# A change to a kernel

A Trainium2 kernel in Tile. Each change is traced through the code before it is run; then its result is given, and at the end why.

## The inputs

From the reference program:

~~~python
D_MODEL = 2048
BATCH = 1
SEQ = 1024
DEPTH = 1
HEAD_DIM = 128
N_Q_HEADS = 8
N_KV_HEADS = 2
GQA_GROUP = N_Q_HEADS // N_KV_HEADS
ATTN_WIDTH = N_Q_HEADS * HEAD_DIM
KV_WIDTH = N_KV_HEADS * HEAD_DIM
WINDOW = 128
BLOCK = 128
SPAN = BLOCK + 2 * WINDOW
N_BUCKETS = 32
MAX_DISTANCE = 128
POOL_SIZES = (2, 4, 8, 16)
N_POOL_GROUPS = len(POOL_SIZES)
POOL_WIDTH = D_MODEL // 2
POOL_GROUP_WIDTH = POOL_WIDTH // N_POOL_GROUPS
SPLIT_WIDTHS = (ATTN_WIDTH, KV_WIDTH, KV_WIDTH, ATTN_WIDTH, POOL_WIDTH, POOL_WIDTH)
SPLIT_POINTS = tuple(int(s) for s in np.cumsum(SPLIT_WIDTHS)[:-1])
IN_WIDTH = int(sum(SPLIT_WIDTHS))
N_BRANCHES = 2
EPS = 1e-6
NEG_INF = -1e30
kernel_name = "hybrid_swa_pool_gated_encoder"
_drawn_inputs = setup_inputs
def setup_inputs(seed: int = 0) -> dict:
    key = jax.random.key(seed)
    ks = jax.random.split(key, 18)
    D = D_MODEL
    nrm = lambda k, shape, s: jax.random.normal(k, shape, jnp.float32) * s
    return {
        "x": nrm(ks[0], (BATCH, SEQ, D), 1.0),
        "c": nrm(ks[1], (BATCH, D), 1.0),
        "rel_bias_table": nrm(ks[2], (N_BUCKETS, N_Q_HEADS), 0.5),
        "w_ada": nrm(ks[3], (DEPTH, D, 3 * D), 0.1 * D ** -0.5),
        "b_ada": nrm(ks[4], (DEPTH, 3 * D), 0.02),
        "pre_norm_g": 1.0 + nrm(ks[5], (DEPTH, D), 0.05),
        "post_norm_g": 1.0 + nrm(ks[6], (DEPTH, D), 0.05),
        "w_in": nrm(ks[7], (DEPTH, D, IN_WIDTH), D ** -0.5),
        "attn_sink": nrm(ks[8], (DEPTH, N_Q_HEADS), 0.5),
        "w_pool_group": nrm(ks[9], (DEPTH, N_POOL_GROUPS, POOL_GROUP_WIDTH, POOL_GROUP_WIDTH),
                            POOL_GROUP_WIDTH ** -0.5),
        "pool_scale": 1.0 + nrm(ks[10], (DEPTH, POOL_WIDTH), 0.1),
        "w_branch_attn": nrm(ks[11], (DEPTH, ATTN_WIDTH, D), ATTN_WIDTH ** -0.5),
        "w_branch_pool": nrm(ks[12], (DEPTH, POOL_WIDTH, D), POOL_WIDTH ** -0.5),
        "w_merge": nrm(ks[13], (DEPTH, D, N_BRANCHES * D), D ** -0.5),
        "b_merge": nrm(ks[14], (DEPTH, N_BRANCHES * D), 0.02),
        "w_out": nrm(ks[15], (DEPTH, D, D), D ** -0.5),
    }
def setup_inputs(seed=0):
    import zlib
    import numpy as np
    out = dict(_drawn_inputs(seed))
    spreads = {}
    factors = {'rel_bias_table': 8.0,
     'b_ada': 2.788,
     'pre_norm_g': 8.0,
     'post_norm_g': 8.0,
     'attn_sink': 8.0,
     'pool_scale': 8.0,
     'w_branch_attn': 5.722,
     'b_merge': 37.48}
    for name, (base, spread) in spreads.items():
        noise = np.random.default_rng([zlib.crc32(name.encode()), seed]).standard_normal(out[name].shape)
        drawn = base * np.exp(spread * noise) if base else spread * noise
        out[name] = __import__('jax').numpy.asarray(drawn.astype(out[name].dtype))
    for name, factor in factors.items():
        out[name] = (out[name] * factor).astype(out[name].dtype)
    return out
~~~

## The kernel

This version passes the check below. Parts that the changes do not touch are left out, as marked.

~~~python
import math
from collections import deque
from contextlib import ExitStack
import numpy as np
import concourse.bass as bass
import concourse.tile as tile
from concourse import mybir
from concourse.masks import make_identity
from concourse._compat import with_exitstack
F32 = mybir.dt.float32
F32R = mybir.dt.float32r
AF = mybir.ActivationFunctionType
# ... lines 13 to 15 left out
DRAM = bass.MemoryType.DRAM
P = 128
S = 1024
D = 2048
KT = D // P
# ... lines 21 to 25 left out
NB = S // P
# ... lines 27 to 29 left out
COL_Q, COL_K, COL_V, COL_GA, COL_U, COL_GP = 0, 1024, 1280, 1536, 2560, 3584
HALF = KT // 2
SEEDED = ("z0", "z1")
MOVING = ("B11", "T3", "T2", "B21", "T4", "T1", "B22")
@with_exitstack
def encoder_layer(ctx: ExitStack, tc: tile.TileContext, x, c, table, w_ada, b_ada, pre_g,
# ... lines 36 to 40 left out
    w_ada, w_in, w_pg, w_ba, w_bp, w_merge, w_out = (
        w[0] for w in (w_ada, w_in, w_pg, w_ba, w_bp, w_merge, w_out))
    def pool(name, bufs=1, **kw):
        return tc.tile_pool(name=name, bufs=bufs, reuse_waits="tile", **kw)
    const = ctx.enter_context(pool("const"))
    big = ctx.enter_context(pool("big", 56))
    wp = ctx.enter_context(pool("wpool"))
    dram = ctx.enter_context(tc.tile_pool(name="dram", bufs=1, space=DRAM))
    psum = ctx.enter_context(tc.tile_pool(name="psum", bufs=4, space=PSUM))
    cnt, pairs_, last_mm, last_lo = [0], [0], [None], [None]
    def uid(s):
        cnt[0] += 1
        return f"{s}_{cnt[0]}"
    def bank(tag, name="b"):
        return psum.tile([P, 512], F32, tag=tag, name=uid(name), bufs=1 if tag in SEEDED else 2)
    def slot(name, dt=F32R, shape=(P, 512)):
        return big.tile(list(shape), dt, tag="big", name=uid(name))
# ... lines 58 to 62 left out
    def placed(f):
        with ExitStack() as order:
            for ins in (last_mm[0], last_lo[0]):
                order.enter_context(tc.issue_after(ins.ins))
            f()
    def add(o, a, b, eng=None):
        (eng or nc.vector).tensor_tensor(o, a, b, ALU.add)
    def sub(o, a, b, eng=None):
        (eng or nc.vector).tensor_tensor(o, a, b, ALU.subtract)
    load = nc.sync.dma_start
    store = nc.sync.dma_start
    side_load = side_store = nc.gpsimd.dma_start
    ident = const.tile([P, P], F32, name="ident")
    make_identity(nc, ident)
    ones = const.tile([P, 1], F32, name="ones")
    nc.vector.memset(ones, 1.0)
    eps_t = const.tile([P, 1], F32, name="eps_t")
    nc.vector.memset(eps_t, EPS)
    sink_t = const.tile([P, NH], F32, name="sink_t")
    cols = const.tile([P, 104], F32, name="cols")
    sc = const.tile([P, KT], F32, name="sc")
    modc = const.tile([P, 2, KT], F32, name="modc")
    rstd = const.tile([P, NB], F32, name="rstd")
    NIN = 4608
    KS = 4
    RAMP = 6
    bias_d = dram.tile([NH, P * LINE], F32, name="bias_d")
    line_d = dram.tile([NH, LINE], F32, name="line_d")
    part_d = dram.tile([NIN + 2 * D, S], F32, name="part_d")
    ramp_d = [dram.tile([256, S], F32, name=f"ramp_d{i}") for i in range(RAMP)]
    proj_d = dram.tile([NIN + 2 * D, S], F32, name="proj_d")
    ya_d = dram.tile([NH * P, S], F32, name="ya_d")
    yp_d = dram.tile([NH * P, S], F32, name="yp_d")
    mp_d = dram.tile([D, S], F32, name="mp_d")
    po_d = dram.tile([S, D], F32, name="po_d")
    m_d = dram.tile([D, S], F32, name="m_d")
# ... lines 99 to 105 stand in the diff
        op[name][j] = (hi, lo)
    def new_op(n=4):
        return {m: [None] * n for m in MOVING}
    def pre_op(j, h1, h2, tmp):
        sub(h1[j][1], h1[j][1], h1[j][0])
        t2 = tmp()
        sub(t2, h2[j][1], h1[j][1])
        return t2
    def fill_op(op, js, h1, h2, t2):
        for j in js:
            put(op, "B11", j, h1[j][0])
            sub(h1[j][0], t2[j], h1[j][0])
        for j in js:
            put(op, "T3", j, h1[j][0])
        for j in js:
            put(op, "T2", j, t2[j])
        for j in js:
            put(op, "B21", j, h2[j][0])
            sub(h2[j][0], h2[j][0], t2[j])
        for name, src in (("T4", lambda j: h2[j][0]), ("T1", lambda j: h1[j][1]),
                          ("B22", lambda j: h2[j][1])):
            for j in js:
# ... lines 128 to 130 left out
    def load_raws(w, n0, row0, js):
        nj = len(js)
        r0 = row0 + ktile(0, js[0]) * P
        rows = w[r0:r0 + 2 * nj * P, n0:n0 + 256].rearrange("(j k p) n -> k p j n", k=2, p=P)
        if nj == 2:
            r = wp.tile([P, 2, 2, 256], F32, tag="raw", name=uid("raw"), bufs=4)
            halves = [r[:, 0], r[:, 1]]
        else:
            halves = [wp.tile([P, 4, 256], F32, tag="raw", name=uid("raw"), bufs=4) for _ in range(2)]
        for kh in range(2):
            load(halves[kh], rows[kh])
        return [[h[:, :, nt * P:(nt + 1) * P] for h in halves] for nt in range(2)]
    def load_parts(ev, part):
        parts = {}
        for blk in ("22", "21", "11", "12"):
            parts[blk] = ev.tile([P, 512], F32, tag="ev", name=uid("part"))
            load(parts[blk], part(blk))
# ... lines 148 to 154 stand in the diff
            hi = wp.tile([P, nj, P], F32R, tag="whi", name=uid("whi"), bufs=4)
            lo = wp.tile([P, nj, P], F32R, tag="wlo", name=uid("wlo"), bufs=4)
            last_lo[0] = split(hi, lo, src)
            return hi, lo
        def product(wts, mov, ps, fresh=False):
            hi, lo = wts
            for n, (w_, m_) in enumerate(((hi, 0), (hi, 1), (lo, 0))):
                for i, j in enumerate(js):
                    last_mm[0] = nc.tensor.matmul(ps, w_[:, i], op[mov][j][m_],
                                                  start=fresh and i == 0 and n == 0,
                                                  stop=i == nj - 1 and n == 2, skip_group_check=True)
        def new(name):
            return evs[0].tile([P, 512], F32, tag="ev", name=uid(name))
        def read(name, blk, ps):
            t = new(name)
            if part is None or name == "u2":
                nc.scalar.activation(t, ps, AF.Copy)
                ps = t
            if part is not None:
                add(t, ps, parts[blk])
            return t
        def result(blk, ps):
            if part is None:
                finish(blk, ps, None, new("c"))
            else:
                finish(blk, ps, parts[blk], parts[blk])
        pairs_[0] += 1
        bx, bz, bv = bank("mm", "X"), bank(SEEDED[pairs_[0] % 2], "Z"), bank("mm", "V")
        product(prep(a11), "B11", bx, True)
        nc.scalar.activation(bz, bx, AF.Copy)
        yield
        s3 = wp.tile([P, nj, P], F32, tag="ws", name=uid("ws"))
        sub(s3, a11, a21)
        product(prep(s3), "T3", bv, True)
# ... lines 189 to 192 left out
        product(prep(a11), "T2", bz)
        u2 = read("u2", "21", bz)
        yield
        product(prep(a12), "B21", bx)
        result("11", bx)
        sub(a12, a12, a11)
        yield
        def t4():
            product(prep(a22), "T4", bv)
            finish("21", bv, u2, u2)
        def t1():
            product(prep(a21), "T1", bz)
            u4 = new("u4")
            nc.scalar.activation(u4, bz, AF.Copy)
            add(p7, p7, u4)
# ... lines 208 to 211 left out
        product(prep(a12), "B22", bz)
        result("12", bz)
        yield
    def block(d, n0):
        def at(blk):
            r0 = n0 + (P if blk[0] == "2" else 0)
            s0 = 512 if blk[1] == "2" else 0
            return d[r0:r0 + P, s0:s0 + 512]
        return at
    def to_dram(dst):
        def finish(blk, ps, addend, res):
            if ps is not None and addend is None:
                nc.scalar.activation(res, ps, AF.Copy)
            elif ps is not None:
# ... lines 226 to 236 stand in the diff
            else:
# ... lines 238 to 243 stand in the diff
                placed(side.popleft())
        late.append(gen)
    def weight_of(n0):
        return (w_in, n0) if n0 < NIN else (w_merge, n0 - NIN)
    mid = ExitStack()
    xa2 = mid.enter_context(pool("xa2"))
    ramp = ExitStack()
    rp = ramp.enter_context(pool("ramp"))
    ev_ctx = ExitStack()
    evs[0] = ev = ev_ctx.enter_context(pool("ev1", 9, side="right"))
    early = ExitStack()
    ep = early.enter_context(pool("early", side="right"))
    rows = ev.tile([P, 512], F32, tag="ev", name="rows")[0:104, 0:P]
    for r0, src in ((0, c[0]), (16, b_ada[0, 0:D]), (32, b_ada[0, D:2 * D]),
# ... lines 258 to 261 left out
    nsink_t = const.tile([P, NH], F32, name="nsink_t")
    nc.vector.tensor_scalar(nsink_t, sink_t, -1.0, None, op0=ALU.mult)
    pr = bank("at")
    nc.tensor.transpose(pr[:, 0:104], rows, ident[0:104, 0:104])
    nc.vector.tensor_copy(cols, pr[:, 0:104])
    nc.scalar.activation(sc, cols[:, 0:16], AF.Silu)
    scz = xa2.tile([P, KT, 32], F32, name="scz")
    nc.vector.memset(scz, 0.0)
    nc.vector.tensor_copy(scz[:, :, 0], sc)
    XT = [rp.tile([P, HALF, 512], F32, name=f"XT{s}") for s in range(2)]
    xts = {}
    def fetch_rows_of_x(s):
        for si in range(4 * s, 4 * s + 4):
            for q in range(4):
                xts[si, q] = slot("xt", F32)
                load(xts[si, q], x[si * P:(si + 1) * P, q * 512:(q + 1) * 512])
    junk = [bank("at", "junk") for _ in range(2)]
    def norm_rows(si):
        ssq = ep.tile([P, 8], F32, tag="ssq", name=f"ssq{si}", bufs=4)
        for q in range(4):
            xt = xts[si, q]
# ... lines 283 to 290 left out
        for q in range(2):
            xt = xts[si, q]
# ... lines 293 to 296 left out
            pt = bank(("mm", SEEDED[si % 2])[q], "XT1")
# ... lines 298 to 321 left out
    def ada_slots(m, queue):
        tiles = []
        for kc in range(KT):
            tiles.append(slot("ada", F32, (P, 2, 256)))
            queue(tiles[kc], w_ada[kc * P:(kc + 1) * P, 0:2 * D].rearrange("p (g n) -> p g n", g=2)
                  [:, :, m * 256:(m + 1) * 256])
        return tiles
    def modulation(m, tiles):
        pv = []
# ... lines 331 to 346 left out
    def modulation_steps(m):
        st_ = {}
        def step(kc):
# ... lines 350 to 355 left out
            at = xa.tile([P, 2, 512], F32, tag="xa", name=uid("ada"))
# ... lines 357 to 371 left out
    ORDER = ([COL_K, COL_V] + [b + i * 256 for i in range(4) for b in (COL_Q, COL_GA)]
# ... lines 373 to 380 left out
    def fill_steps(j):
# ... lines 382 to 384 left out
        def begin():
# ... lines 386 to 389 left out
            put(op, "B11", j, b11)
        def sums():
            t2.append(rp.tile([P, 512], F32, tag="tf", name=uid("tf"), bufs=2))
            sub(b12, b12, b11)
            sub(t2[0], b22, b12)
            sub(b11, t2[0], b11)
        def fourth():
            put(op, "B21", j, b21)
            sub(b21, b21, t2[0])
        return [begin, sums, lambda: put(op, "T3", j, b11), lambda: put(op, "T2", j, t2[0]), fourth,
                lambda: put(op, "T4", j, b21), lambda: put(op, "T1", j, b12), lambda: put(op, "B22", j, b22)]
    def all_of(steps):
        for s_ in steps:
            s_()
    fetch_rows_of_x(0)
    fetch_rows_of_x(1)
    ada = [ada_slots(0, load)]
    raws = [load_raws(*weight_of(ORDER[0]), 0, (0, 1))]
    for si in range(NB):
        norm_rows(si)
    early.close()
    claim((0,))
# ... lines 412 to 431 stand in the diff
        ahead = jj * RAMP + i + 3
# ... lines 433 to 439 stand in the diff
                  if i == RAMP - 1 else None)
    assert not side
    ramp.close()
    pev = ramp.enter_context(pool("rampev", 6))
    for i in range(RAMP):
        ramp_pair(1, i, parts[i], (3, lambda i=i: parts.update({i + 1: load_parts(pev, block(ramp_d[i + 1], 0))}))
                  if i < RAMP - 1 else None)
    flush()
    ramp.close()
    xa = mid.enter_context(pool("xa", 5))
    i = RAMP
    def pass1(n, side, every=(0, 2, 4, 6), then=None):
        nonlocal i
        for m in range(n):
            w, n0 = weight_of(ORDER[i])
            run(strassen(w, n0, 0, range(4), op, to_dram(block(part_d, ORDER[i]))),
                side, every, None, then if m == n - 1 else None)
            i += 1
    gate_ctx = ExitStack()
    gp = gate_ctx.enter_context(pool("gatep"))
    gacc = gp.tile([P, D], F32, name="gacc")
    def gate_step(kc, q):
        qs = slice(q * 1024, (q + 1) * 1024)
        at = xa.tile([P, 1024], F32, tag="xa", name=uid("gada"))
        side_load(at, w_ada[kc * P:(kc + 1) * P, 2 * D + q * 1024:2 * D + (q + 1) * 1024])
        if kc == 0:
            nc.vector.tensor_scalar(gacc[:, qs], at, sc[:, 0:1], None, op0=ALU.mult)
        else:
            nc.vector.scalar_tensor_tensor(gacc[:, qs], at, sc[:, kc:kc + 1], gacc[:, qs],
                                           op0=ALU.mult, op1=ALU.add)
    tab = gp.tile([33, NH], F32, name="tab")
    def bias_lines():
        nc.gpsimd.memset(tab, 1.0)
        side_load(tab[0:32, :], table)
        oh = ev.tile([P, 512], F32, tag="ev", name="oh")[0:33, :]
        side_load(oh, onehot)
        pb = bank("sc")
        nc.tensor.matmul(pb[0:NH, :], tab, oh, start=True, stop=True)
        bl = ev.tile([P, 512], F32, tag="ev", name="bl")[0:NH, :]
        nc.scalar.activation(bl, pb[0:NH, :], AF.Copy)
# ... lines 480 to 501 stand in the diff
        t = [[tile_() for _ in range(2)] for _ in range(2)]
        for k in range(2):
            for h_ in range(2):
                side_load(t[k][h_], w_out[r0 + k * P:r0 + (k + 1) * P, h_ * 1024 + n0:h_ * 1024 + n0 + 512])
        def sums():
            (a11, a21), (a12, a22) = t
            sub(a21, a11, a21)
            sub(a22, a22, a21)
            add(a11, a11, a22)
            sub(a12, a12, a22)
            for n, s_ in enumerate((a11, a21, a12, a22)):
                side_store(ws_d[q][j * P:(j + 1) * P, n * 512:(n + 1) * 512], s_)
        return sums
    def with_sums(steps, first, stride, ns, tile_):
        got = {}
        def begin(f, n):
            got[n] = weight_sums(n, tile_)
            f()
        def end(f, n):
            f()
            got.pop(n)()
        for i_, n in enumerate(ns):
            a, b = first + i_ * stride, first + i_ * stride + 3
            steps[a] = lambda f=steps[a], n=n: begin(f, n)
            steps[b] = lambda f=steps[b], n=n: end(f, n)
        return steps
    steps = [s_ for m in (2, 3) for s_ in modulation_steps(m)]
    steps += [lambda kc=kc, q=q: gate_step(kc, q) for q in range(2) for kc in range(KT)]
    def in_ring():
        if not halves:
            t = xa.tile([P, 2, 512], F32, tag="xa", name=uid("wsum"))
            halves.extend([t[:, 0], t[:, 1]])
# ... lines 534 to 541 stand in the diff
    mid.close()
    ev_ctx.close()
    ev_ctx = ExitStack()
    evs[0] = ev = ev_ctx.enter_context(pool("ev1b", 6, side="right"))
    mid = ExitStack()
    sp = mid.enter_context(pool("src"))
# ... lines 548 to 554 stand in the diff
        side_load(xt, x[si * P:(si + 1) * P, c0:c0 + 512])
        nc.scalar.activation(xt, xt, AF.Copy, scale=rstd[:, si:si + 1])
        return xt
    def turn_x(si, q, xt):
        pt = bank("sc")
        for j in range(4):
            nc.tensor.transpose(pt[:, j * P:(j + 1) * P], xt[:, j * P:(j + 1) * P], ident)
        nc.scalar.activation(H[si // 4][:, 4 * q:4 * q + 4, (si % 4) * P:(si % 4 + 1) * P],
                             pt.rearrange("p (k t) -> p k t", k=4), AF.Copy)
    held = {}
# ... lines 565 to 575 stand in the diff
        t2[j] = pre_op(j, h1, h2, x_tile)
    side.extend(lambda j=j: pre(j) for j in range(4))
    def put_all(o, name, h1, h2, t2):
        for j in range(4):
            src = {"B11": h1[j][0], "T3": h1[j][0], "T2": t2[j], "B21": h2[j][0], "T4": h2[j][0],
                   "T1": h1[j][1], "B22": h2[j][1]}[name]
            put(o, name, j, src)
            if name == "B11":
                sub(h1[j][0], t2[j], h1[j][0])
            elif name == "B21":
                sub(h2[j][0], h2[j][0], t2[j])
    def refill(*h):
        o = new_op()
        part_of = lambda *names: [lambda n=n: put_all(o, n, *h) for n in names]
        return o, {4: part_of("B11")}, part_of("T3", "T2"), {0: part_of("B21"), 1: part_of("T4"),
                                                             3: part_of("T1"), 5: part_of("B22")}
    op2, ahead, before, among = refill(h1, h2, t2)
    pass1(PAIRS - i, side, (0, 1, 3, 4, 6), ahead)
# ... lines 594 to 597 left out
    side = deque()
    def next_pair(every=(0, 1, 3, 4, 6), then=None):
        n = ORDER[pidx[0]]
        w, n0 = weight_of(n)
        run(strassen(w, n0, HALF * P, range(4), op, to_dram(block(proj_d, n)),
                     block(part_d, n)), side, every, None, then)
        pidx[0] += 1
    next_pair(then=among)
    mid.close()
    for _ in range(3):
        next_pair()
    with pool("attn") as ap:
        kv = {}
        def take_kv(kvh, what, halves=(0, 1)):
            if 0 in halves:
                kv[what] = tuple(ap.tile([P, S], F32R, tag=what + n, name=uid(what)) for n in ("hi", "lo"))
            hi, lo = kv[what]
            col = (COL_K if what == "k" else COL_V) + kvh * P
            for s in halves:
                sl = slice(s * 512, (s + 1) * 512)
# ... lines 618 to 625 left out
        qraw, q, bt, g, pr, pv = {}, {}, {}, {}, {}, {}
        LAG_T, LAG_V = 1, 2
        UNITS = [(hp, j) for hp in range(NH // 2) for j in range(NB)]
# ... lines 629 to 637 left out
        def split_q(e):
            hi = ap.tile([P, 512], F32R, tag=f"qhi{e}", name=uid("qhi"))
# ... lines 640 to 653 left out
        def scores(u, e):
# ... lines 655 to 666 left out
            nc.vector.tensor_tensor_reduce(out=p, in0=sps, in1=bt[e][:, off:off + n * P],
                                           scale=-1.0, scalar=nsink_t[:, h:h + 1], op0=ALU.add,
# ... lines 669 to 675 left out
        def turn(u, e):
            _, n = blk(UNITS[u][1])
            if e == 0:
                pv[u] = [ap.tile([P, 3, 2, P], F32R, tag=f"pp{i}", name=uid("pp")) for i in range(2)]
            p = pr.pop((u, e))
            pt = bank("at", "PT")
# ... lines 682 to 684 left out
        def values(u):
# ... lines 686 to 688 left out
            po = bank("at", "PV")[:, 0:2 * P]
# ... lines 690 to 729 left out
    with pool("pool") as pp:
        pooled, sil = {}, {}
        def window(g, w, j):
# ... lines 733 to 752 left out
            hi = pp.tile([P, S], F32R, tag="phi", name=f"phi{i}", bufs=2)
# ... lines 754 to 757 left out
        def mix(g, j):
# ... lines 759 to 771 left out
            for s in range(2):
                sl = slice(s * 512, (s + 1) * 512)
                ps = bank("at")
                for k in range(2):
                    hi, lo = pooled[2 * g + k]
# ... lines 777 to 790 left out
    sp = ysrc.enter_context(pool("ysrc"))
    def y_steps(yd, store_to):
        def get(k, s):
            t = sp.tile([P, 512], F32, tag="y", name=uid("y"), bufs=16)
            load(t, yd[k * P:(k + 1) * P, s * 512:(s + 1) * 512])
            h1, h2, _ = store_to
# ... lines 797 to 811 left out
    evs[0] = ev = ev_ctx.enter_context(pool("ev3", 6, side="right"))
    for b, w in enumerate((w_ba, w_bp)):
# ... lines 814 to 832 left out
        def fetch_gate(i, blk, b=b):
            gt = ev.tile([P, 512], F32, tag="gt", name=uid("gt"), bufs=4)
# ... lines 835 to 839 left out
        for _ in range(4):
            fetch_gate(*wanted.popleft())
        for i in range(8):
            def finish(blk, ps, addend, res, gates=gates, i=i, b=b):
                gt = gates.pop((i, blk))
                if ps is not None and addend is None:
                    nc.vector.tensor_tensor(res, ps, gt, ALU.mult)
                else:
                    if ps is not None:
                        add(res, ps, addend)
                    nc.vector.tensor_tensor(res, res, gt, ALU.mult)
                if b == 0:
                    store(block(mp_d, i * 256)(blk), res)
                else:
# ... lines 854 to 856 left out
                    else:
                        dst = ev.tile([P, 512], F32, tag="pv", name=uid("pv"), bufs=2)
                    load(dst, block(mp_d, i * 256)(blk))
                    add(dst, dst, res)
                    if i >= KS:
                        store(block(m_d, i * 256)(blk), dst)
                    elif blk == "12":
                        merged_sums(i)
                if wanted:
                    fetch_gate(*wanted.popleft())
            if b == 1 and i == 7:
                side.extend([lambda: None] * 3)
                side.extend(lambda j=j: put(op_m, "B11", j, m_t[2 * j, 0]) for j in range(KS))
            run(strassen(w, i * 256, 0, range(4), op, finish), side,
                (0, 2, 4) if b == 0 else range(7))
        flush()
        assert not side
    def mslot(name, dt=F32, shape=(P, 512)):
        return mr.tile(list(shape), dt, tag="mraw", name=uid(name))
# ... lines 876 to 885 stand in the diff
            return
        q, name = queue.popleft()
        tiles = []
        for g in range(0, KS, 2):
            r = wp.tile([P, 2, 512], F32, tag="raw", name=uid("wr"), bufs=4)
            if name[0] == "a":
                r0, n0 = (q // 2 * 8 + 2 * g) * P, (int(name[1]) - 1) * 1024 + q % 2 * 512
                load(r, w_out[r0:r0 + 4 * P, n0:n0 + 512]
                     .rearrange("(j k p) n -> k p j n", k=2, p=P)[int(name[2]) - 1])
            else:
                c0 = SUMS.index(name) * 512
                load(r, ws_d[q][g * P:(g + 2) * P, c0:c0 + 512].rearrange("(j p) n -> p j n", p=P))
            tiles += [r[:, 0], r[:, 1]]
        loaded.append(tiles)
    def prep_wo():
        if not loaded:
# ... lines 902 to 908 stand in the diff
                lo = wp.tile([P, 512], F32R, tag="wlo", name=uid("wlo"), bufs=4)
            split(hi, lo, src)
            ws.append((hi, lo))
        ready.append(ws)
    def product(mov, banks, fresh, by_rows=False):
        ws = ready.popleft()
        load_wo()
        order = [(t, j) for t in range(4) for j in range(KS)] if by_rows else \
            [(t, j) for j in range(KS) for t in range(4)]
        for t, j in order:
            hi, lo = op[mov][j]
            wh, wl = ws[j]
            ts_ = slice(t * P, (t + 1) * P)
            for n, (m_, w_) in enumerate(((hi, wh), (hi, wl), (lo, wh))):
                nc.tensor.matmul(banks[t], m_[:, ts_], w_, start=fresh and j == 0 and n == 0,
                                 stop=j == KS - 1 and n == 2, skip_group_check=True)
        prep_wo()
    def four(tag, bufs=4):
        return [ev.tile([P, 512], F32, tag=tag, name=uid(tag), bufs=bufs) for _ in range(4)]
# ... lines 928 to 951 stand in the diff
        product("B21", bx, False)
# ... lines 953 to 959 stand in the diff
        product("T1", bx, True)
        summed("22", u3, bx)
        fetch_op(4)
        product("T4", bz, False)
        copied("21", bz)
        fetch_op(5)
        product("B22", bx, False)
        summed("12", u2, bx)
        fetch_op(6)
    def put_first(n):
        if n == 0:
            for j in range(KS):
                put(op, "B21", j, m_t[2 * j + 1, 0])
                sub(m_t[2 * j + 1, 0], m_t[2 * j + 1, 0], mt2[j])
        elif n < 5:
            name, k, s = (("T3", 0, 0), ("T1", 0, 1), ("T4", 1, 0), ("B22", 1, 1))[n - 1]
            for j in range(KS):
                put(op, name, j, m_t[2 * j + k, s])
    def later_sums(j):
        b = [[mslot("lm") for _ in range(2)] for _ in range(2)]
        t2 = mslot("lt")
        for k in range(2):
            for s in range(2):
                r0 = (8 + 2 * j + k) * P
                load(b[k][s], m_d[r0:r0 + P, s * 512:(s + 1) * 512])
        sub(b[0][1], b[0][1], b[0][0])
        sub(t2, b[1][1], b[0][1])
        sub(b[0][0], t2, b[0][0])
        sub(b[1][0], b[1][0], t2)
        for name, t in (("T1", b[0][1]), ("T2", t2), ("T3", b[0][0]), ("T4", b[1][0])):
            store(mt_d[name][j * P:(j + 1) * P, :], t)
    later_op = new_op(KS)
    def put_later(n):
        if n < 2:
# ... lines 994 to 1000 stand in the diff
                r0, s = (8 + 2 * j + int(name[1]) - 1) * P, int(name[2]) - 1
                load(t, m_d[r0:r0 + P, s * 512:(s + 1) * 512])
            put(later_op, name, j, t)
    def first_fetch(n):
        put_first(n)
        if n >= 5:
            later_sums(n - 5)
    def new_banks(q):
        sets = [[bank(g, "OUT") for g in SETS[(q + k) % 2]] for k in range(2)]
        return sets
    load_wo()
    load_wo()
    prep_wo()
# ... lines 1014 to 1135 stand in the diff
        'b_merge', 'w_out']
def _bucket_rows():
    rel = np.arange(LINE) - 255
    n = np.abs(rel)
    nf = np.maximum(n, 1).astype(np.float32)
    large = 8 + (np.log(nf / np.float32(8)) / np.float32(math.log(16.0)) * np.float32(8)).astype(np.int32)
    large = np.minimum(large, 15)
    bucket = np.where(rel > 0, 16, 0) + np.where(n < 8, n, large)
    rows = np.zeros((33, LINE), np.float32)
    ok = n <= 128
    rows[bucket[ok], np.arange(LINE)[ok]] = 1.0
    rows[32, ~ok] = NEG
    return rows
def kernel(**inputs):
# ... lines 1150 to 1154 left out
    for name, a in given:
        arrays[f"in_{name}_dram"] = a
        args.append(nc.dram_tensor(f"in_{name}_dram", a.shape, mybir.dt.from_np(a.dtype),
                                   kind="ExternalInput").ap())
    args.append(nc.dram_tensor("out_0_dram", (1, S, D), F32, kind="ExternalOutput").ap())
# ... lines 1160 to 1163 left out
~~~

## The check

Each version is built for the chip and then run in the instruction-level simulator with its race detector on. The run must end, and the outputs must be finite and agree with the reference within bounds. A version can fail by a data race, a semaphore race, a deadlock, NaN or inf, wrong values, a read of memory that it has not written, or a refusal by the build. The simulator fills memory that was never written with NaN and refuses most reads of bytes that still belong to an earlier tile. Tile gives a tile its slot at its first write; tiles of one tag take their slots in the order in which the code first writes them, while other ready work may be reordered; a deadlock over slots is found when the kernel is built.

## Change 1, to the kernel above

~~~diff
--- before.py
+++ after.py
@@ -99,7 +99,6 @@
     pg_d = dram.tile([1, D], F32, name="pg_d")
     ws_d = [dram.tile([KS * P, 4 * 512], F32, name=f"ws_d{q}") for q in range(4)]
     mt_d = {n: dram.tile([KS * P, 512], F32, name=f"mt_{n}") for n in ("T1", "T2", "T3", "T4")}
-    o_d = dram.tile([S, D // 2], F32, name="o_d")
     def put(op, name, j, src):
         hi, lo = op[name][j] or (slot(f"{name}h"), slot(f"{name}l"))
         split(hi, lo, src)
@@ -148,7 +147,7 @@
         return parts
     def strassen(w, n0, row0, js, op, finish, part=None, raws=None, swap=False):
         nj = len(js)
-        raws = raws or load_raws(w, n0, row0, js)
+        raws = raws or fetched.popleft()
         (a11, a12), (a21, a22) = raws
         parts = load_parts(evs[0], part) if callable(part) else part
         def prep(src):
@@ -226,11 +225,14 @@
                 add(res, ps, addend)
             store(dst(blk), res)
         return finish
-    late, evs = [], [None]
+    late, evs, fetched, wanted_w = [], [None], deque(), deque()
+    def fetch_weights():
+        if wanted_w:
+            fetched.append(load_raws(*wanted_w.popleft(), range(4)))
     def flush():
         if late:
             next(late.pop())
-    def run(gen, side=None, every=(0, 2, 4, 6), at=None, then=None):
+    def run(gen, side=None, every=(0, 2, 4, 6), at=None, then=None, ahead=True):
         for i in range(7):
             if i == 2:
                 flush()
@@ -238,6 +240,8 @@
                 next(gen)
             for f in (then or {}).get(i, ()):
                 f()
+            if i == 3 and ahead:
+                fetch_weights()
             if at and i == at[0]:
                 at[1]()
             if side and i in every:
@@ -412,20 +416,24 @@
     ada.append(ada_slots(1, load))
     claim((1,))
     raws += [load_raws(*weight_of(ORDER[i]), 0, (0, 1)) for i in (1, 2)]
-    ada += [ada_slots(m, side_load) for m in (2, 3)]
+    mark = const.tile([P, 1], F32, name="mark")
+    come = ada[1][KT - 3][:, 0, 0:1]
+    with tc.issue_after(nc.gpsimd.tensor_tensor(mark, come, come, ALU.add).ins):
+        ada += [ada_slots(m, side_load) for m in (2, 3)]
     for m in range(2):
         all_of(modulation(m, ada[m]))
+        if m == 1:
+            for tag in SEEDED * 5:
+                hi = op["B11"][0][0]
+                nc.tensor.matmul(bank(tag, "OPEN"), hi[:, 0:P], hi, start=True, stop=True)
         all_of(fill_steps(m))
     claim((2, 3))
     side = deque([lambda: None] * (7 * RAMP))
-    for m, g0, f0 in ((2, 4, 12), (3, 15, 27)):
+    for m, g0, f0 in ((2, 10, 14), (3, 19, 27)):
         for n, f in enumerate(modulation(m, ada[m])):
-            side[g0 + 2 * n] = f
+            side[g0 + (m - 1) * n] = f
         for n, f in enumerate(fill_steps(m)):
             side[f0 + 2 * n] = f
-    for tag in SEEDED:
-        hi = op["B11"][0][0]
-        nc.tensor.matmul(bank(tag, "OPEN"), hi[:, 0:P], hi, start=True, stop=True)
     def ramp_pair(jj, i, parts, at):
         w, n0 = weight_of(ORDER[i])
         dst = block(part_d, ORDER[i]) if jj else block(ramp_d[i], 0)
@@ -433,7 +441,10 @@
         if ahead < 2 * RAMP:
             raws.append(load_raws(*weight_of(ORDER[ahead % RAMP]), 0, ((0, 1), (2, 3))[ahead // RAMP]))
         run(strassen(w, n0, 0, (2 * jj, 2 * jj + 1), op, to_dram(dst), parts, raws[jj * RAMP + i]),
-            side, range(7), at)
+            side, range(7), at, ahead=jj * RAMP + i == 2 * RAMP - 1)
+    wanted_w.extend((*weight_of(n0), 0) for n0 in ORDER[RAMP:])
+    wanted_w.extend((*weight_of(n0), HALF * P) for n0 in ORDER)
+    wanted_w.extend((w, n * 256, 0) for w in (w_ba, w_bp) for n in range(8))
     parts = {}
     for i in range(RAMP):
         ramp_pair(0, i, None, (4, lambda: parts.update({0: load_parts(ev, block(ramp_d[0], 0))}))
@@ -480,22 +491,22 @@
         side_store(line_d, bl)
         side_store(bias_d.rearrange("h (p l) -> h p l", l=LINE),
               bass.AP(line_d.tensor, line_d.offset, [[LINE, NH], [0, P], [1, LINE]]))
-    gsum = {}
-    def gate_row(n):
-        if n < 8:
-            gsum[n] = bank("at")
-            nc.tensor.matmul(gsum[n][0:1, 0:256], ones, gacc[:, n * 256:(n + 1) * 256],
-                             start=True, stop=True)
-        n -= 1
-        if n < 0:
-            return
-        sl = slice(n * 256, (n + 1) * 256)
-        grow = gp.tile([1, 3, 256], F32, tag="grow", name=uid("grow"))
-        side_load(grow[:, 0, :], b_ada[0:1, 2 * D + n * 256:2 * D + (n + 1) * 256])
-        side_load(grow[:, 1, :], post_g[0:1, sl])
-        add(grow[:, 2, :], gsum.pop(n)[0:1, 0:256], grow[:, 0, :])
-        nc.vector.tensor_tensor(grow[:, 2, :], grow[:, 2, :], grow[:, 1, :], ALU.mult)
-        side_store(pg_d[:, sl], grow[:, 2, :])
+    grow = gp.tile([KT, 4, P], F32, name="grow")
+    gcol = gp.tile([P, KT], F32, name="gcol")
+    def gate_columns():
+        pg = bank("at")
+        for k in range(KT):
+            nc.tensor.matmul(pg[:, k:k + 1], gacc[:, k * P:(k + 1) * P], ones, start=True, stop=True)
+        nc.vector.tensor_copy(gcol, pg[:, 0:KT])
+    def gate_row():
+        pt = bank("at")
+        nc.tensor.transpose(pt[0:KT, 0:P], gcol, ident)
+        add(grow[:, 2], pt[0:KT, 0:P], grow[:, 0])
+        nc.vector.tensor_tensor(grow[:, 3], grow[:, 2], grow[:, 1], ALU.mult)
+        side_store(pg_d.rearrange("a (r p) -> (a r) p", p=P), grow[:, 3])
+    def fetch_gate_row():
+        side_load(grow[:, 0], b_ada[0, 2 * D:3 * D].rearrange("(r p) -> r p", p=P))
+        side_load(grow[:, 1], post_g[0].rearrange("(r p) -> r p", p=P))
     def weight_sums(n, tile_):
         q, j = n // 4, n % 4
         r0, n0 = (q // 2 * 8 + 2 * j) * P, q % 2 * 512
@@ -534,8 +545,8 @@
         return halves.popleft()
     halves = deque()
     side = deque(with_sums(steps, 14, 6, range(8), in_ring))
-    side.extend(lambda n=n: gate_row(n) for n in range(9))
-    side.insert(100, bias_lines)
+    side.extend((gate_columns, gate_row))
+    side.insert(9, lambda: (fetch_gate_row(), bias_lines()))
     pass1(-(-len(side) // 4), side)
     assert not side
     gate_ctx.close()
@@ -548,7 +559,9 @@
     H = [sp.tile([P, HALF, 512], F32, name=f"H{s}") for s in range(2)]
     h = {HALF + k: [H[s][:, k] for s in range(2)] for k in range(HALF)}
     def x_tile():
-        return sp.tile([P, 512], F32, tag="xt2", name=uid("xt"), bufs=8)
+        return sp.tile([P, 512], F32, tag="xt2", name=uid("xt"), bufs=4)
+    def sum_tile():
+        return sp.tile([P, 512], F32, tag="ws2", name=uid("wsum"), bufs=4)
     def fetch_x(si, q):
         xt = x_tile()
         c0 = 1024 + q * 512
@@ -565,11 +578,11 @@
     def x_step(n):
         if n < 2 * NB:
             held[n] = fetch_x(n // 2, n % 2)
-        if n >= 2:
-            turn_x((n - 2) // 2, n % 2, held.pop(n - 2))
-    steps = [lambda n=n: x_step(n) for n in range(2 * NB + 2)]
+        if n >= 3:
+            turn_x((n - 3) // 2, (n - 3) % 2, held.pop(n - 3))
+    steps = [lambda n=n: x_step(n) for n in range(2 * NB + 3)]
     steps += [lambda k=k, s=s: modulate((nc.scalar, nc.vector)[s], h[k][s], k) for k in h for s in range(2)]
-    side = deque(with_sums(steps, 2, 4, range(8, 16), x_tile))
+    side = deque(with_sums(steps, 2, 4, range(8, 16), sum_tile))
     h1, h2 = ({j: h[HALF + ktile(kh, j)] for j in range(4)} for kh in range(2))
     t2 = {}
     def pre(j):
@@ -876,10 +889,11 @@
     op = op_m
     PRODUCTS = (("B11", "a11"), ("T2", "s2"), ("B21", "a12"), ("T3", "s3"), ("T1", "s1"), ("T4", "a22"),
                 ("B22", "s4"))
+    BLOCKS = (0, 1, 3, 2)
     ORDERS = [PRODUCTS] * 3 + [PRODUCTS[:4] + (PRODUCTS[5], PRODUCTS[4], PRODUCTS[6])]
     SUMS = ("s1", "s3", "s4", "s2")
     SETS = (("sc", "sc", "at", "at"), ("mm", "mm", *SEEDED))
-    queue = deque((q, w) for q in range(4) for _, w in ORDERS[q])
+    queue = deque((q, w) for n, q in enumerate(BLOCKS) for _, w in ORDERS[n])
     loaded, ready = deque(), deque()
     def load_wo():
         if not queue:
@@ -902,7 +916,7 @@
             return
         ws = []
         for src in loaded.popleft():
-            if not queue and not loaded:
+            if len(queue) + len(loaded) == 1:
                 hi, lo = slot("whi"), slot("wlo")
             else:
                 hi = wp.tile([P, 512], F32R, tag="whi", name=uid("whi"), bufs=4)
@@ -928,24 +942,30 @@
     def at_rows(d, blk, t, i):
         r0, n0 = (int(blk[1]) - 1) * 512 + t * P, (int(blk[0]) - 1) * (d.shape[1] // 2) + i * 512
         return d[r0:r0 + P, n0:n0 + 512]
-    def out_sums(q, banks, fetch_op):
-        i = q % 2
+    def out_sums(i, banks, fetch_op, keep=None):
         bx, bz = banks
+        def tiles(tag):
+            return four(tag) if keep is None else [mslot("po") for _ in range(4)]
+        def done(name, t, r):
+            if keep is None:
+                store(at_rows(po_d, name, t, i), r)
+            else:
+                keep.setdefault(name, []).append(r)
         def copied(name, ps):
             for t in range(4):
-                r = ev.tile([P, 512], F32, tag="pv", name=uid("c"), bufs=2)
+                r = ev.tile([P, 512], F32, tag="pv", name=uid("c"), bufs=2) if keep is None else mslot("po")
                 nc.scalar.activation(r, ps[t], AF.Copy)
-                store(at_rows(po_d, name, t, i), r)
+                done(name, t, r)
         def summed(name, r, ps):
             for t in range(4):
                 add(r[t], ps[t], r[t])
-                store(at_rows(po_d, name, t, i), r[t])
+                done(name, t, r[t])
         product("B11", bx, True)
         for t in range(4):
             nc.scalar.activation(bz[t], bx[t], AF.Copy)
         fetch_op(0)
         product("T2", bz, False)
-        u2 = four("ev")
+        u2 = tiles("ev")
         for t in range(4):
             nc.scalar.activation(u2[t], bz[t], AF.Copy)
         fetch_op(1)
@@ -953,7 +973,7 @@
         copied("11", bx)
         fetch_op(2)
         product("T3", bz, False)
-        u3 = four("gt")
+        u3 = tiles("gt")
         for t in range(4):
             nc.scalar.activation(u3[t], bz[t], AF.Copy)
         fetch_op(3)
@@ -994,7 +1014,7 @@
             later_sums(2 + n)
         name = PRODUCTS[n][0]
         for j in range(KS):
-            t = mslot("lm")
+            t = ev.tile([P, 512], F32, tag=("gt", "ev")[n % 2], name=uid("lm"), bufs=4)
             if name[0] == "T":
                 load(t, mt_d[name][j * P:(j + 1) * P, :])
             else:
@@ -1014,122 +1034,107 @@
     for j in range(KS):
         put(op, "T2", j, mt2[j])
         sub(m_t[2 * j, 0], mt2[j], m_t[2 * j, 0])
+    kept, last = {}, {}
     out_sums(0, new_banks(0), first_fetch)
-    out_sums(1, new_banks(1), put_later)
+    out_sums(1, new_banks(1), put_later, kept)
     op = later_op
     pgrow = []
     for n in range(2):
         pgrow.append(mr.tile([P, D // 2], F32, tag="raw2", name=uid("pgrow"), bufs=2))
         load(pgrow[n], pg_d[0:1, n * D // 2:(n + 1) * D // 2].to_broadcast([P, D // 2]))
     ssq = const.tile([P, NB, 4], F32, name="ssq")
-    parts, rows_x, rows_o = {}, {}, {}
-    def fetch_sums(i, blk):
-        parts[blk] = [mslot("po") for _ in range(4)]
+    rows_x = {}
+    def fetch_sums(blk, tile_):
+        last[blk] = [tile_() for _ in range(4)]
         for t in range(4):
-            load(parts[blk][t], at_rows(po_d, blk, t, i))
+            side_load(last[blk][t], at_rows(po_d, blk, t, 0))
     def squares(i, blk, t, r):
         junk = ev.tile([P, 512], F32, tag="pv", name=uid("jk"), bufs=2)
         si, sl_ = (int(blk[1]) - 1) * 4 + t, 2 * i + int(blk[0]) - 1
         nc.scalar.activation(junk, r, AF.Square, accum_out=ssq[:, si, sl_:sl_ + 1])
-    def weigh(i, blk, r):
-        nc.vector.tensor_tensor(r, r, pgrow[int(blk[0]) - 1][:, i * 512:(i + 1) * 512], ALU.mult)
+    def weigh(i, blk, r, ps):
+        nc.vector.tensor_tensor(r, ps, pgrow[int(blk[0]) - 1][:, i * 512:(i + 1) * 512], ALU.mult)
     def take(i, blk, ps, r):
         for t in range(4):
             add(r[t], ps[t], r[t])
             squares(i, blk, t, r[t])
-            weigh(i, blk, r[t])
-            if i == 0:
-                store(at_rows(o_d, blk, t, 0), r[t])
+            weigh(i, blk, r[t], r[t])
     def seeded(ps, r):
         for t in range(4):
             add(r[t], ps[t], r[t])
+    def opening(banks, r12, then):
+        bx, bz = banks
+        product("B11", bx, True)
+        for t in range(4):
+            nc.scalar.activation(bz[t], bx[t], AF.Copy)
+        then()
+        product("T2", bz, False)
+        seeded(bz, r12)
+        product("B21", bx, False)
+    def ev_tile(tag):
+        return ev.tile([P, 512], F32, tag=tag, name=uid("po"), bufs=4)
     bx, bz = new_banks(2)
-    fetch_sums(0, "12")
-    product("B11", bx, True)
-    for t in range(4):
-        nc.scalar.activation(bz[t], bx[t], AF.Copy)
-    fetch_sums(0, "11")
-    product("T2", bz, False)
-    seeded(bz, parts["12"])
-    fetch_sums(0, "22")
-    product("B21", bx, False)
-    take(0, "11", bx, parts["11"])
+    opening((bx, bz), kept["12"], lambda: None)
+    take(1, "11", bx, kept["11"])
     product("T3", bz, False)
-    seeded(bz, parts["22"])
-    fetch_sums(0, "21")
+    seeded(bz, kept["22"])
+    fetch_sums("12", lambda: ev_tile("ev"))
+    fetch_sums("11", lambda: ev_tile("gt"))
     product("T1", bx, True)
-    take(0, "22", bx, parts["22"])
+    take(1, "22", bx, kept["22"])
     product("T4", bz, False)
-    take(0, "21", bz, parts["21"])
+    take(1, "21", bz, kept["21"])
     product("B22", bx, False)
-    take(0, "12", bx, parts["12"])
-    def by_dma(half, t, n):
-        return n in (0, 2) if half == 0 else n == 0 and t == 0
+    take(1, "12", bx, kept["12"])
     def fetch_rows(half, t):
         si = half * 4 + t
-        rows_x[si] = [None if by_dma(half, t, n) else slot("xr", F32) for n in range(4)]
-        rows_o[si] = [slot("orow", F32) for _ in range(2)]
-        for n in range(2):
-            load(rows_o[si][n], o_d[si * P:(si + 1) * P, n * 512:(n + 1) * 512])
+        rows_x[si] = [slot("xr", F32) for _ in range(4)]
         for n in range(4):
-            if rows_x[si][n] is not None:
-                load(rows_x[si][n], x[si * P:(si + 1) * P, n * 512:(n + 1) * 512])
+            side_load(rows_x[si][n], x[si * P:(si + 1) * P, n * 512:(n + 1) * 512])
     def finish_rows(half, t):
         si = half * 4 + t
         s_ = const.tile([P, 4], F32, tag="st", name=uid("st"), bufs=2)
         nc.vector.tensor_reduce(s_[:, 0:1], ssq[:, si], op=ALU.add, axis=AX.X)
         nc.scalar.activation(s_[:, 1:2], s_[:, 0:1], AF.Sqrt, bias=eps_t, scale=1.0 / D)
         nc.vector.reciprocal(s_[:, 2:3], s_[:, 1:2])
-        o_ = {0: rows_o[si][0], 2: rows_o[si][1], 1: parts[f"1{half + 1}"][t], 3: parts[f"2{half + 1}"][t]}
-        for n in (0, 2, 3, 1):
-            at = slice(si * P, (si + 1) * P), slice(n * 512, (n + 1) * 512)
-            if by_dma(half, t, n):
-                nc.scalar.activation(o_[n], o_[n], AF.Copy, scale=s_[:, 2:3])
-                nc.gpsimd.dma_start(o_[n], x[at], accum_op=ALU.add)
-            else:
-                nc.vector.scalar_tensor_tensor(o_[n], o_[n], s_[:, 2:3], rows_x[si][n],
-                                               op0=ALU.mult, op1=ALU.add)
-            store(out[at], o_[n])
+        for n in (1, 3, 2, 0):
+            o_ = (last, kept)[n % 2][f"{n // 2 + 1}{half + 1}"][t]
+            nc.vector.scalar_tensor_tensor(o_, o_, s_[:, 2:3], rows_x[si][n], op0=ALU.mult, op1=ALU.add)
+            store(out[si * P:(si + 1) * P, n * 512:(n + 1) * 512], o_)
     bx, bz = new_banks(3)
-    fetch_sums(1, "12")
-    product("B11", bx, True)
-    for t in range(4):
-        nc.scalar.activation(bz[t], bx[t], AF.Copy)
-    fetch_sums(1, "11")
-    product("T2", bz, False)
-    seeded(bz, parts["12"])
-    fetch_sums(1, "22")
-    fetch_sums(1, "21")
-    product("B21", bx, False)
-    take(1, "11", bx, parts["11"])
+    def fetch_second():
+        for blk in ("22", "21"):
+            fetch_sums(blk, lambda: slot("po", F32))
+    opening((bx, bz), last["12"], fetch_second)
+    take(0, "11", bx, last["11"])
     for t in range(2):
         fetch_rows(0, t)
     product("T3", bz, False)
     for t in range(4):
-        add(bx[t], bz[t], parts["21"][t])
+        add(bx[t], bz[t], last["21"][t])
     for t in range(4):
-        add(bz[t], bz[t], parts["22"][t])
-        sub(parts["12"][t], parts["12"][t], bz[t])
+        add(bz[t], bz[t], last["22"][t])
+        sub(last["12"][t], last["12"][t], bz[t])
     for t in range(2, 4):
         fetch_rows(0, t)
-    def summed_rows(half, ps, r):
-        for t in range(4):
-            squares(1, f"2{half + 1}", t, ps[t])
-            nc.vector.tensor_tensor(r[t], ps[t], pgrow[1][:, 512:1024], ALU.mult)
-    product("T4", bx, False)
-    summed_rows(0, bx, parts["21"])
+    product("T4", bx, False, by_rows=True)
+    for t in range(2):
+        fetch_rows(1, t)
     for t in range(4):
+        squares(0, "21", t, bx[t])
+        weigh(0, "21", last["21"][t], bx[t])
+        finish_rows(0, t)
+    product("T1", bz, False, by_rows=True)
+    for t in range(2, 4):
         fetch_rows(1, t)
-    product("T1", bz, False)
-    summed_rows(1, bz, parts["22"])
     for t in range(4):
-        finish_rows(0, t)
+        squares(0, "22", t, bz[t])
+        weigh(0, "22", last["22"][t], bz[t])
+        add(bz[t], bz[t], last["12"][t])
     product("B22", bz, False, by_rows=True)
     for t in range(4):
-        r = parts["12"][t]
-        add(r, bz[t], r)
-        squares(1, "12", t, r)
-        weigh(1, "12", r)
+        squares(0, "12", t, bz[t])
+        weigh(0, "12", last["12"][t], bz[t])
         finish_rows(1, t)
 _INS = ['x', 'c', 'rel_bias_table', 'w_ada', 'b_ada', 'pre_norm_g', 'post_norm_g', 'w_in',
         'attn_sink', 'w_pool_group', 'pool_scale', 'w_branch_attn', 'w_branch_pool', 'w_merge',
~~~

### Trace

**1. The hunks in order.**
- `o_d` is removed.
- `strassen` takes weights from `fetched.popleft()`. `fetch_weights` and `wanted_w` are added, and `run` fetches at `i == 3`.
- A GpSimd `mark` is placed before the ada 2 and 3 loads.
- The OPEN matmuls on `z0`/`z1` become ten and move before `fill_steps(1)`. The side indices change.
- `gate_row` becomes `gate_columns`, `gate_row` and `fetch_gate_row`. `bias_lines` goes to index 9.
- `xt2` goes to 4 buffers, `ws2` with 4 is added, and the lag of `turn_x` is 3.
- `BLOCKS` is (0,1,3,2), and a different weight set uses big slots.
- `out_sums` can keep its results in `mraw`. The `lm` tiles of `put_later` move to `gt`/`ev`.
- The last two blocks and the row finish are rewritten.

**2. Weight queue.** Does each `strassen` pop its own weights?
- `wanted_w` holds ORDER[6:] at row 0, then all of ORDER at `HALF * P`, then 16 branch blocks.
- ORDER covers 4608 + 4096 columns, so 34 pairs, and the entries are 28 + 34 + 16 = 78.
- The twelve ramp pairs pass `raws`. Only number 11 has `ahead` true, and its `i == 3` fetches entry 0. Each later run pops one entry at its first `next(gen)` and fetches the next at 3.
- The last run finds `wanted_w` empty. The orders agree with `pass1`, `next_pair` and the branch loop.

**3. The `raw` tag, 4 buffers.** A `range(4)` load takes two tiles. At `i == 3` of run n the live tiles are n's two. The tail of n-1, its `B22` on `a12`, was traced by `flush()` at `i == 2`. The new two fit without depending on later code. At ramp pair 11 only one ramp tile is still needed. `load_wo` begins after every fetched entry is consumed.

**4. The `mark`.** `come` is `ada[1][13][:, 0, 0:1]`, loaded on sync. `mark` is [P,1] in `const`, SBUF on both sides, so legal for GpSimd. The ada 2 and 3 loads follow it on that queue. Can ada[1] depend on them? Its slots come from tiles traced earlier, and its load uses the sync queue. No cycle appears. `claim` is left out.

**5. OPEN matmuls.** `op["B11"][0][0]` is written by `fill_steps(0)` in trip m=0, before the m=1 read. Each matmul covers [P,512] with start, so every bit of both banks ends set. The transposes of `norm_rows` into those banks are traced earlier. The Trainium skill's PSUM page says ScalarE writes leave the bits alone, so `T2` onto the seeded `bz` still adds.

**6. Ramp side indices.** The old layout (4, stride 2, fills at even indices from 12) implies at most four modulation steps.
- m=2 now has 10, 11, 12, 13, and fills 14, 16, ..., 28.
- m=3 has 19, 21, 23, 25, and fills 27, ..., 41.
- Nothing collides, and 41 is the last of 42 entries. `ramp_pair(1, 0)` starts after index 41, so operands 2 and 3 are complete.
- `tf` has two buffers, and its users at 16–22 and 29–35 do not crowd it.

**7. Gate row.** `matmul(pg[:, k:k+1], gacc[:, k*P..], ones)` gives [128,1] column sums for k = 0..15. Each start clears bits, but nothing accumulates, and data stays. `gcol` transposed is [16,128], and row r, column p is element r·128+p. `b_ada`, `post_g` and `pg_d` are viewed the same way. `grow[:, 0]` and `grow[:, 1]` are loaded at side index 9, far before `gate_row`. The add has one PSUM input. `at` banks with cleared bits are later reopened by full `B11` starts: block 0 has `bx` on sc/at, and block 1 seeds them after that.

**8. `xt2`.** `x_step(n)` fetches n, then turns n-3: live n-3..n, four tiles. n=3 turns (0,0), and n=18 turns 15 as (7,1). Then `pre` takes four lasting tiles after all turns. `ws2` uses four per sum, from index 2+4k to 5+4k, and the last is 33 in a list of 35. The 39 side steps need 8 pairs. The gate change shortens the earlier list, so no fewer pairs remain here.

**9. Block order.** q=3 has row half 1 and columns i=1, q=2 the same half and i=0. Kept sums are from q=1 (i=1), and `po_d` holds i=0. The third block uses `kept`, the fourth `last`. Product orders: third B11,T2,B21,T3,T1,T4,B22; fourth has T4 before T1, as `ORDERS[3]`. These match the calls.

**10. `mraw` and `lm`.** Block 1 keeps u2, 11, u3 and 21: 16 tiles, as many as the old `po` set, of which all four blocks were live together. `later_sums(3)` adds five transient tiles when only u2 is live. `put_later`'s `lm` uses `gt` for even n and `ev` for odd, four each. In block 1 `u2`/`u3` no longer take those tags, and each `put` releases them. `last["12"]` and `last["11"]` take `ev` and `gt` afterwards and nobody follows.

**11. Big slots in the last block.** `later_op` fills 56.
- After B11, 8 are free and `fetch_second` takes 8.
- After B21, 24 are free and 16 used.
- After T3, 32 are free and 24 used.
- `prep_wo` for set 27 runs in product T4 with `len(queue) + len(loaded) == 1`, and its 8 make 32.
- `fetch_rows(1, 0..1)` makes 40, covered by T4's release.
- The last 8 make at most 48 after T1. Set 28 goes to `wp`, whose buffers set 26 frees.

No need points forward.

**12. Last-block algebra.** After T3, `bx` = u3 + p21, then T4 gives 21. `bz` = u3 + p22, and `last["12"]` = p12 + u2 − bz. T1 gives 22. `squares` and `weigh` read it before `add(bz, bz, last["12"])`, giving p12 + u2 + T1, and B22 completes 12. Both bank sets have set bits, so adds onto vector-written data hold.

**13. Row finish.** n=1,3 select `kept`, n=2,0 `last`, with key `n//2+1`, matching the column (blk0−1)·1024 + i·512. `ssq` columns 2,3 come from the third block, 0,1 from the fourth. Half 0 needs 11 and 21 of both, half 1 needs 12 and 22, all traced first. `po_d` reads on GpSimd follow sync stores, a DRAM tile dependency that Tile tracks.

**14. Weighing.** No fault is found. The riskiest access is set 27's eight big slots, closed by the release of `B11`, `T2`, `B21` and `T3` before the T4 product ends. Unseen are `claim`, the `mraw` count and other users of `x_tile`. A pass is expected.

Verdict before the run: it passes the check (chance of passing: 80 in 100).

### Result

The version passed the check. It also gave the right result on a Trainium2 chip.

## Why change 1 passed

A near version read memory that it had not written, or went out of bounds:

~~~text
RuntimeError: Attempt to read data for sbuf tensor T2h_171_762 (id: 163) accessed memory that's potentially conflicting with
  - ada_123_528 (line 57, id: 131)
~~~

From that version to this one:

~~~diff
--- before.py
+++ after.py
@@ -430,7 +430,7 @@
     claim((2, 3))
     side = deque([lambda: None] * (7 * RAMP))
-    for m, g0, f0 in ((2, 10, 14), (3, 20, 25)):
+    for m, g0, f0 in ((2, 10, 14), (3, 19, 27)):
         for n, f in enumerate(modulation(m, ada[m])):
-            side[g0 + n] = f
+            side[g0 + (m - 1) * n] = f
         for n, f in enumerate(fill_steps(m)):
             side[f0 + 2 * n] = f
~~~

The place where it could most easily have broken is the hand-indexed `side` list. `modulation` and `fill_steps` are stored by plain assignment, so a later write to the same index silently deletes the earlier step.

In the near version m=3 has `g0` 20 with stride 1. The m=2 fills sit at 14, 16, 18, 20, 22, 24, 26, 28. With four modulation steps the m=3 ones take 20 to 23 and replace two fills. Index 20 held `put(op, "T2", j, t2[0])` and index 22 held `fourth`, which puts `B21`. Operand 2's `T2` was then never filled, while the `T2` product still read it. The message names a `T2h` tile whose bytes still belong to an `ada` tile, which fits. The name gives no j, but operand 2's is the only `T2` put whose index is overwritten: operand 3's fills run at 25, 27, ..., 39.

Here `side[g0 + (m - 1) * n] = f` with `(3, 19, 27)` puts m=3's steps at 19, 21, 23, 25, all odd, between the even fills. Its own fills run 27 to 41, and m=2's steps take 10 to 13 before 14. All 42 entries are used at most once. The overwriting rule comes from the code; that the read is refused comes from the message. `modulation`'s length is unprinted, but the old layout (4, 6, 8, 10, then fills from 12) allows at most four.

The trace in hindsight. Step 6 decided it: it listed both sets of indices, found that none coincide and that 41 is the last entry, and took the bound of four steps from the old layout. The near version's message confirms that this was the live risk. Step 14 ranked set 27's eight big slots as riskiest; no run shown tests that place by itself. The body of `claim` is left out, as steps 4 and 14 say, and so is the `mraw` count behind step 10. The passing build and run settle both doubts for the simulator, and the right result on the chip is reported separately.

To carry over. When steps are stored by index into a shared schedule list, write out every index of each series with its stride and check that no later assignment replaces a step which fills an operand.
